# A change to a kernel

A Trainium2 kernel in raw Bass. Each change is traced through the code before it is run; then its result is given, and at the end why.

## The inputs

From the reference program:

~~~python
D_MODEL = 1024
BATCH = 1
SEQ = 256
DEPTH = 1
HEAD_DIM = 64
N_HEADS_A = 8
N_KV_A = 2
GQA_GROUP = N_HEADS_A // N_KV_A
N_HEADS_B = 8
WIDTH_A = N_HEADS_A * HEAD_DIM
WIDTH_B = N_HEADS_B * HEAD_DIM
KV_WIDTH_A = N_KV_A * HEAD_DIM
IN_WIDTH = WIDTH_A + 2 * KV_WIDTH_A + 3 * WIDTH_B
D_FF = 2816
CONV_WIDTH = 3
GRID_W = 64
ROPE_THETA = 10000.0
ROPE_AXIS_DIM = HEAD_DIM // 2
Q_BLOCK = 128
DIL_BLOCK = 64
DILATED_PATTERNS = ((128, 1), (512, 4), (2048, 16))
NORM_EPS = 1e-6
NEG_INF = -1e30
DEPTH_2 = 2
CTX_LEN = 256
ATT_HEADS = 8
ATT_HEAD_DIM = 64
ATT_QK_DIM = ATT_HEADS * 2 * ATT_HEAD_DIM
ATT_V_DIM = ATT_HEADS * 2 * ATT_HEAD_DIM
ROPE_BASE = 10000.0
ROPE_PAIRS = ATT_HEAD_DIM // 4
SSD_D_INNER = 2 * D_MODEL
SSD_HEAD_DIM = 64
SSD_HEADS = SSD_D_INNER // SSD_HEAD_DIM
SSD_GROUPS = 8
SSD_STATE = 128
SSD_CONV = 5
SSD_CHUNK = 128
SSD_CONV_DIM = SSD_D_INNER + 2 * SSD_GROUPS * SSD_STATE
D_FF_2 = 4 * D_MODEL
N_BRANCH = 2
N_MOD = 6
_drawn_inputs = setup_inputs
def setup_inputs(seed=0):
    out = dict(first_inputs(seed))
    for name, value in second_inputs(seed + 1).items():
        if name != "x":
            out[name + "_2"] = value
    return out
def setup_inputs(seed=0):
    import zlib
    import numpy as np
    out = dict(_drawn_inputs(seed))
    spreads = {}
    factors = {'conv_b': 4.52,
     'norm_mix_g_2': 4.553,
     'conv_b_2': 8.0,
     'ssd_d_2': 8.0,
     'ssd_norm_g_2': 7.683,
     'lambda_q1_2': 4.79,
     'lambda_k1_2': 8.0,
     'lambda_q2_2': 8.0,
     'lambda_k2_2': 8.0,
     'attn_subln_g_2': 8.0}
    for name, (base, spread) in spreads.items():
        noise = np.random.default_rng([zlib.crc32(name.encode()), seed]).standard_normal(out[name].shape)
        drawn = base * np.exp(spread * noise) if base else spread * noise
        out[name] = __import__('jax').numpy.asarray(drawn.astype(out[name].dtype))
    for name, factor in factors.items():
        out[name] = (out[name] * factor).astype(out[name].dtype)
    return out
~~~

## The kernel

This version passes the check below. Parts that the changes do not touch are left out, as marked.

~~~python
from contextlib import ExitStack, contextmanager
import numpy as np
import concourse.bass as bass
from concourse import mybir
F32 = mybir.dt.float32
F32R = mybir.dt.float32r
ALU = mybir.AluOpType
ACT = mybir.ActivationFunctionType
AX = mybir.AxisListType
P = 128
SEQ = 256
T = 2 * SEQ
D = 1024
KT = D // P
LT = SEQ // P
TT = T // P
HD = 64
# ... lines 18 to 22 left out
SSD_IN = 2048
GROUPS = 8
# ... lines 25 to 28 left out
HIDT = HID // P
YT = SSD_IN // P
N_MOD = 48
SLOTS = 4
SLAB = 2048
# ... lines 34 to 36 left out
    ident = (i == j).astype(np.float32)
    heads = (i // HD == j // HD).astype(np.float32)
    ones = np.ones((P, P), np.float32)
# ... lines 40 to 57 left out
    cols = [ident, heads, ones, turn(16), turn(32),
            (i > j), (i < j), (i <= j), (i >= j),
            np.cos(ang1), np.sin(ang1), np.cos(ang2), np.sin(ang2)]
# ... lines 61 to 69 left out
    def skip(self, sem, k=1):
        self.n[sem.name] = self.n.get(sem.name, 0) + k
# ... lines 72 to 76 left out
    def made(self, sem, k=1):
        self.skip(sem, k)
        return sem, k
    def need(self, sem, k=1):
        self.skip(sem, k)
        return sem, self.value(sem)
# ... lines 83 to 96 left out
def two_blocks(nc, a, const, out):
    with ExitStack() as ctx:
# ... lines 99 to 102 left out
        PS = ctx.enter_context(nc.psum_tensor("PS", [P, 8, 512], F32))
        n_const = const.shape[1]
        K = sb("constants", [P, n_const])
        AT, n_work = {}, 0
        with ExitStack() as plain:
# ... lines 108 to 112 left out
            xT = work("xT", KT, T)
            hT = work("hT", KT, T)
# ... lines 115 to 129 left out
        ident, heads, ones, turn1, turn2, t_gt, t_lt, t_le, t_ge = (
# ... lines 131 to 137 left out
        rows, pieces = {}, []
# ... lines 139 to 162 left out
        V = sb("V", [P, n_rows])
# ... lines 164 to 175 left out
        mod = sb("mod", [P, N_MOD, 2])
# ... lines 177 to 180 left out
        hgate = sb("hgate", [P, KT, 2])
        eps = sb("eps", [P, 1])
        spare = sb("spare", [P, 1])
        stat = sb("stat", [P, 256])
# ... lines 185 to 198 left out
        dve_freed = sem("dve_freed")
        turned = sem("turned")
        turned_freed = sem("turned_freed")
        fence = sem("fence")
        act_step = sem("act_step")
# ... lines 204 to 209 stand in the diff
            sem, ("head_sq", "head_ms", "head_rms", "head_normed", "rot_ready", "rot_done"))
        s_ready, max_ready, p_ready, a_ready, t_ready, at_ready, o_ready, o_done = map(
            sem, ("s_ready", "max_ready", "p_ready", "a_ready", "t_ready", "at_ready", "o_ready", "o_done"))
        y_squared, y_summed, tok_rms, tok_scaled = map(sem, ("y_squared", "y_summed", "tok_rms", "tok_scaled"))
        conv_mid, taps_done, gate_act = map(sem, ("conv_mid", "taps_done", "gate_act"))
        dt_abs, dt_exp, dt_one, dt_ln, dta_ready, dec_ready, dec_exp = map(
            sem, ("dt_abs", "dt_exp", "dt_one", "dt_ln", "dta_ready", "dec_ready", "dec_exp"))
        conv_tanh, chan_ready, z_tanh = map(sem, ("conv_tanh", "chan_ready", "z_tanh"))
        dta_rounded, dta_split = map(sem, ("dta_rounded", "dta_split"))
# ... lines 219 to 230 left out
        relu_ready, squared = map(sem, ("relu_ready", "squared"))
        gated, out_ready, stored = map(sem, ("gated", "out_ready", "stored"))
# ... lines 233 to 239 left out
        def aside(buf, cols):
# ... lines 241 to 271 left out
        x_back = [view(big2, KT * T, KT, T), view(big2, KT * T, KT, SEQ)]
        y_diag = view(K, 9 * P, TT, P)
# ... lines 274 to 277 left out
        gate_at = [slabs_at("big2"), [AT["big1"] + 2 * SLAB, AT["big1"] + 3 * SLAB] + slabs_at("big2")]
        mlp_at = [slabs_at("mid_o"), slabs_at("mid_a") + [AT["mid_o"] + SLAB, AT["mid_o"]]]
        first_mlp = [[AT["big1"] + 2 * SLAB, AT["big1"] + 3 * SLAB], mlp_at[1][0:2]]
        out_sq = [view(big1, 0, KT, T), view(mid_v, SLAB, KT, SEQ)]
# ... lines 282 to 340 left out
        def _(sp):
# ... lines 342 to 353 left out
            sp.dma_start(xin[:, LT:TT, :], a["ctx_2"][0].rearrange("(t p) d -> p t d", p=P)).then_inc(x_loaded, 16)
# ... lines 355 to 485 left out
        def _(pe):
# ... lines 487 to 528 left out
            def split_weights(hi_at, lo_at, kt, width, k, place=None):
                s, n = slab[0] % SLOTS, splits[0]
                hi_at = hi_at if place is None else [place]
# ... lines 532 to 536 left out
            def to_features(n, rhs, cols, freed, kt=KT, width=256, halves=1, loads=1, body=None,
# ... lines 538 to 540 left out
                body = body or SLOTS * halves
                def work(j, i):
# ... lines 543 to 547 left out
                    half = j % halves
# ... lines 549 to 593 left out
            def to_tokens(n, width, n_tok, freed, parts=None, hi_at=None, after=None):
                ring_begin(freed)
                def work(j, i):
# ... lines 597 to 601 left out
                    for t in range(n_tok):
                        b = tile[0] % 4
                        ring_wait(freed)
                        for k in range(KT):
                            for n_pass, (x, w) in enumerate(passes):
                                mm = pe.matmul(PS[:, b, 0:width], x[:, k, t * P:(t + 1) * P], w[:, k, :],
# ... lines 608 to 611 left out
                        if after:
                            after(j * n_tok + t)
                bodies(n, SLOTS, work, [(tile_ready, SLOTS * n_tok), (freed, SLOTS * n_tok)]
                       + [(q, 16) for q in slot_loaded] + [(split_ready, SLOTS)] * (parts is not None))
# ... lines 616 to 624 stand in the diff
                    if k >= first and half == halves - 1:
                        for done in range(0 if k == first else k - 1, k):
                            mean_square(done, sq, cols)
                return after
            def rows(n=1):
                return lambda: pe.wait_ge(*c.need(lo_ready, n))
# ... lines 631 to 693 left out
            def turn_weights(u, n, src=None):
                if src is None:
                    src = amat[:, u % 2, :]
# ... lines 697 to 738 left out
            to_features(4, lambda k: mix1[:, k, :], SEQ, dve_freed, after=one_behind(hT, SEQ))
            mean_square(KT - 1, hT, SEQ)
            c.skip(scaled, KT)
            to_features(FFT, lambda k: hm_hi[1][:, k, :], SEQ, dve_freed, loads=2, body=FFT, row_ready=rows(), aside=2,
                        rest=lambda k: hm_lo[:, k, 0:SEQ], hi_at=up_at, lo_at=up_rest_at)
            splits[0] = 0
# ... lines 745 to 751 stand in the diff
                in_parts = dict(rest=lambda k: h_lo[:, k, 0:q_cols], hi_at=mix_at[l])
                hi = lambda k: h_hi[:, k, 0:q_cols]
                to_features(4, hi, q_cols, act_freed, row_ready=rows(), first_at=first_q[l], **in_parts)
                to_features(4, lambda k: h_hi[:, k, :], T, act_freed, rest=lambda k: h_lo[:, k, :], hi_at=mix_at[l])
                def rotate(n):
                    src = qT[l] if n < KT else kT
                    if n >= 4:
                        pe.wait_ge(*c.need(rot_done))
                    pe.matmul(PS[:, 4 + n % 4, 0:SEQ], turn2, src[:, n % KT, 0:SEQ], start=True, stop=True)\
# ... lines 761 to 818 left out
                to_features(4, lambda k: att_hi[l][:, k, :], q_cols, dve_freed, rest=lambda k: att_lo[l][:, k, :],
                            hi_at=mix_at[l], after=decay_sums)
# ... lines 821 to 827 left out
                def product(n, parts=range(2)):
# ... lines 829 to 831 left out
                    if parts[0] == 0:
# ... lines 833 to 835 left out
                        if freed_before[n]:
                            pe.wait_ge(*c.need(dve_freed, freed_before[n]))
                    width = P if q < 2 else 256
# ... lines 839 to 946 left out
                def skip_gate(j, rows=range(KT)):
                    s, b = (s0 + j) % SLOTS, j % 3
                    if rows[0] == 0:
# ... lines 950 to 953 left out
                        elif freed_before[j]:
                            pe.wait_ge(*c.need(dve_freed, freed_before[j]))
# ... lines 956 to 999 left out
                for f in range(YT):
# ... lines 1001 to 1003 left out
                turn_end()
                pe.wait_ge(*c.need(act_freed, 3))
                to_features(KT, lambda k: y_hi[l][:, k, :], q_cols, dve_freed, kt=YT, width=P,
# ... lines 1007 to 1014 stand in the diff
                hid_parts = dict(rest=lambda k: hid_lo[l][:, k, :], hi_at=mlp_at[l])
                h_of, hid_of = lambda k: hm_hi[l][:, k, :], lambda k: hid_hi[l][:, k, :]
# ... lines 1017 to 1024 stand in the diff
                                after=one_behind(hT, SEQ, 2))
            mean_square(KT - 1, hT, SEQ)
            turn_begin()
            for b in range(2):
                pe.wait_ge(*c.need(scaled, 4))
                for t in range(LT):
                    turn([hT[:, 4 * b + k, t * P:(t + 1) * P] for k in range(4)])
        @block.scalar
        def _(act):
            c = Counts(act)
            tile, bank4, fences = [0], [0], [0]
            for n, p0, m, src in pieces:
                act.dma_start(vstage[p0:p0 + m, n, :], src).then_inc(vec_loaded, 16)
            for name in ("qa_norm_g", "qb_norm_g", "ka_norm_g", "kb_norm_g"):
                r = rows[name]
                for e in range(2):
                    act.dma_start(vstage[r % P:r % P + 1, r // P, e * HD:(e + 1) * HD],
                                  a[name].rearrange("(a b) -> a b", a=1)).then_inc(vec_loaded, 16)
            def stage():
                act.drain().then_inc(*c.made(fence))
                fences[0] += 1
                act.wait_ge(fence, 4 * fences[0])
            def norm(cols):
                for k in range(KT):
                    act.activation(hT[:, k, 0:cols], xT[:, k, 0:cols], ACT.Square).then_inc(*c.made(squares))
# ... lines 1050 to 1057 stand in the diff
                    act.activation(spare[:, 0:1], eps[:, 0:1], ACT.Sqrt)
                act.activation(sq[:, k, 0:cols], xT[:, k, 0:cols], ACT.Square).then_inc(*c.made(squares))
            def round_first(slabs, n, at):
                act.wait_ge(*slab_loaded[slabs[n]])
                act.activation(view(R, at[n], SLAB), ring[:, slabs[n] % SLOTS, :], ACT.Copy).then_inc(*c.made(round_ready))
            def unload(dst, cols, func=ACT.Copy, scale=1.0):
                b = tile[0] % 4
                tile[0] += 1
                act.wait_ge(*c.need(tile_ready))
                act.activation(dst, PS[:, b:b + 1, 0:cols], func, scale=scale).then_inc(*c.made(act_freed))
            def unloads(n, dst, cols, func=ACT.Copy, scale=1.0):
                with c.loop(n // 4, [(tile_ready, 4), (act_freed, 4)]) as i:
                    for j in range(4):
                        unload(dst(i * 4 + j), cols, func, scale)
# ... lines 1072 to 1084 left out
            def turned_to(dst, n, gain=None, freed=turned_freed):
# ... lines 1086 to 1090 left out
                else:
                    act.activation(dst, PS[:, b, 0:n], ACT.Copy, scale=gain).then_inc(*c.made(freed))
# ... lines 1093 to 1102 left out
            for e, name in enumerate(("c_2", "c_ctx_2")):
                act.activation(craw[:, :, e], V[:, rows[name]:rows[name] + KT], ACT.Copy).then_inc(*c.made(act_step))
            act.wait_ge(*c.sofar(act_step))
            act.activation(ctan[:, :, :], craw[:, :, :], ACT.Tanh, scale=0.5).then_inc(*c.made(cond_tanh))
# ... lines 1107 to 1109 left out
            def unload_head(j):
# ... lines 1111 to 1113 left out
                act.activation(sq1[:, j, :], PS[:, b, 0:SEQ], ACT.Square).then_inc(*c.made(head_sq))
                act.activation(raw1[:, j, :], PS[:, b, 0:SEQ], ACT.Copy).then_inc(*c.made(act_freed))
            def head_roots(n):
                act.wait_ge(*c.need(head_ms))
                act.activation(sq1[:, 2 * n:2 * n + 2, :], PS[:, 4 + n % 4, :].rearrange("p (a b) -> p a b", a=2), ACT.Sqrt,
                               scale=1.0 / HD, bias=eps[:, 0:1]).then_inc(*c.made(head_rms))
# ... lines 1120 to 1134 left out
            def exp1(u):
# ... lines 1136 to 1138 left out
                for e in range(2):
                    src = PS[:, 2 * (u % 2) + e, 0:SEQ] if UNITS1[u][0] == "A" else atmp[:, u % 2, e * SEQ:(e + 1) * SEQ]
                    ins = act.activation(prob[:, u % 2, e * SEQ:(e + 1) * SEQ], src, ACT.Exp,
                                         bias=stat[:, 2 * u + e:2 * u + e + 1], accum_out=stat[:, 64 + 2 * u + e:65 + 2 * u + e])
                    if e:
                        ins.then_inc(*c.made(p_ready))
# ... lines 1145 to 1158 left out
            for t in range(LT):
                for e in range(2):
                    act.activation(junk[:, 0:512], o1[:, t, e * 512:(e + 1) * 512], ACT.Square,
                                   accum_out=stat[:, 128 + 2 * t + e:129 + 2 * t + e]).then_inc(*c.made(act_step))
                    act.wait_ge(*c.sofar(act_step))
            act.activation(stat[:, 136:140], stat[:, 128:132], ACT.Sqrt, scale=1.0 / 512, bias=eps[:, 0:1])\
# ... lines 1165 to 1169 left out
            ups = up_slabs
            downs = range(first_slab["down"], first_slab["down"] + 2 * KT)
            for k in range(KT):
                square_of_tile(k, hT, SEQ)
                if k in (3, 5):
                    round_slab(ups, k // 2 - 1, up_at)
            root(SEQ)
            for k in range(KT):
                act.wait_ge(*c.need(scaled))
                act.activation(hm_hi[1][:, k, :], PS[:, 5 + k % 3, 0:SEQ], ACT.Copy).then_inc(*c.made(hi_ready))
            round_slab(ups, 2, up_at)
            c.skip(lo_ready, KT)
            tile0 = tile[0]
            def taps(j):
                for e in range(2):
                    b = (tile0 + 2 * j + e) % 4
                    act.wait_ge(*c.need(tile_ready))
                    act.activation(cv1[:, j % 2, e, :], PS[:, b, 0:SEQ], ACT.Identity, scale=col("conv_w", 44 + 22 * e + j),
                                   bias=col("conv_b", 22 * e + j)).then_inc(*c.made(conv_mid))
# ... lines 1189 to 1202 left out
            for l in range(LAYERS):
                halves = 2 if l == 0 else 1
                q_cols = halves * SEQ
                ny = len(y_chunks(l))
                s0 = first_slab["q", l]
                a0 = first_slab["attn_o", l]
                slabs = [*range(s0, s0 + 16), *range(a0, a0 + 4)]
                if l == 0:
                    square_of_tile(6, hT, T)
                    round_first(slabs, 0, first_q[l])
                    square_of_tile(7, hT, T)
                    root(T)
                    round_first(slabs, 1, first_q[l])
                else:
                    for k in range(KT):
                        if k >= KT - 2:
                            round_first(slabs, k - KT + 2, first_q[l])
                        square_of_tile(k, hT, T)
                    root(T)
                    round_slab(slabs, 2, mix_at[l])
                act.wait_ge(*c.need(mods_ready))
                for k in range(KT):
                    halves_of = [slice(e * SEQ, (e + 1) * SEQ) for e in range(2)]
                    act.wait_ge(*c.need(scaled, 2))
                    for e, r in enumerate(halves_of):
                        act.activation(hT[:, k, r], PS[:, 5 + k % 3, r], ACT.Identity, bias=mod[:, k, e:e + 1])
                    for e, r in enumerate(halves_of):
                        ins = act.activation(h_hi[:, k, r], PS[:, 5 + k % 3, r], ACT.Identity, bias=mod[:, k, e:e + 1])
                    ins.then_inc(*c.made(hi_ready))
# ... lines 1232 to 1257 left out
                act.dma_start(aside(x_aside, q_cols), xT[:, :, 0:q_cols]).then_inc(*c.made(put_aside, 16))
                units = units2(l)
                def exp2(u):
# ... lines 1261 to 1265 left out
                    for e in range(2):
                        act.activation(prob[:, u % 2, e * T:e * T + nk], PS[:, 2 * (u % 2) + e, 0:nk], ACT.Exp,
                                       bias=stat[:, 2 * u + e:2 * u + e + 1],
                                       accum_out=stat[:, 64 + 2 * u + e:65 + 2 * u + e]).then_inc(*c.made(p_ready))
                def sum_squares(u):
                    h, t = units[u]
                    act.wait_ge(*c.need(o_done))
                    act.wait_ge(*c.sofar(act_step))
                    act.activation(rms[:, 0:P], o2[:, t, h * P:(h + 1) * P], ACT.Square,
                                   accum_out=stat[:, 192 + t * HEADS + h:193 + t * HEADS + h]).then_inc(*c.made(act_step))
# ... lines 1276 to 1286 left out
                act.activation(stat[:, 224:224 + ny * HEADS], stat[:, 192:192 + ny * HEADS], ACT.Sqrt, scale=1.0 / P,
                               bias=eps[:, 0:1]).then_inc(*c.made(tok_rms))
# ... lines 1289 to 1305 left out
                act.activation(dtx[2][:, :, :], dtx[1][:, :, :], ACT.Exp, scale=-1.0).then_inc(*c.made(dt_exp))
                for k in range(KT // 2):
                    act.activation(hs_hi[:, k, :], hT[:, k, :], ACT.Copy).then_inc(*c.made(hi_ready))
                act.wait_ge(*c.need(dt_one))
                act.activation(dtx[4][:, :, :], dtx[3][:, :, :], ACT.Ln).then_inc(*c.made(dt_ln))
                for k in range(KT // 2, KT):
                    act.activation(hs_hi[:, k, :], hT[:, k, :], ACT.Copy).then_inc(*c.made(hi_ready))
# ... lines 1313 to 1315 left out
                for t in range(TT):
# ... lines 1317 to 1321 left out
                    if t == 0:
                        act.wait_ge(*c.need(dve_freed, KT // 2))
                        act.dma_start(aside(merged_aside, q_cols)[:, 0:KT // 2, :], merged[l][:, 0:KT // 2, :])\
                            .then_inc(*c.made(half_aside[0], 16))
                act.wait_ge(*c.need(dve_freed, KT // 2))
# ... lines 1327 to 1336 left out
                def middle(g, p, j):
# ... lines 1338 to 1340 left out
                    act.activation(chans[l][p][:, j, 0:cols], PS[:, j % 3, 0:cols], ACT.Identity, scale=V[:, bass.ds(g * st + (cw + 64 + off), 1)],
                                   bias=V[:, bass.ds(g * st + (cb + off), 1)]).then_inc(*c.made(conv_mid))
                def tanh_of(p, j):
                    cols = cols_of(j)
                    act.wait_ge(*c.need(dve_freed))
# ... lines 1346 to 1349 left out
                def gate_of_z(p, b):
                    act.wait_ge(*c.need(tile_ready))
                    act.activation(sz[p][:, 2 * b:2 * b + 2, :], PS[:, (4 + b) % 3, :].rearrange("p (t n) -> p t n", t=2), ACT.Tanh,
                                   scale=0.5).then_inc(*c.made(z_tanh))
# ... lines 1354 to 1366 left out
                def segments(g, t):
                    for d, mask in enumerate((t_le, t_ge)):
                        for r in range(GH):
                            h = 32 * d + g * GH + r
                            for n in range(2):
                                act.activation(seg_parts[d][n][:, r * P:(r + 1) * P], mask, ACT.Copy,
                                               scale=dta_parts[n][:, t, h:h + 1]).then_inc(*c.made(seg_in))
                def squares_of(g, done=act_step):
                    for t in range(ny):
# ... lines 1376 to 1378 left out
                        act.activation(squares_out, yg[:, t, bass.ds(g * GW, GW)], ACT.Square,
                                       accum_out=stat[:, bass.ds(g + (128 + t * GROUPS), 1)]).then_inc(*c.made(done))
# ... lines 1381 to 1385 left out
                def skip_gate(j):
                    act.wait_ge(*c.need(tile_ready))
                    act.activation(gs[:, j, 0:q_cols], PS[:, j % 3, 0:q_cols], ACT.Tanh, scale=0.5).then_inc(*c.made(act_freed))
                def turn_of(g, p, last=None, first=False):
                    after = g + 1 < GROUPS
# ... lines 1391 to 1492 left out
                act.dma_start(x_back[l], aside(x_aside, q_cols)).then_inc(*c.made(taken_back, 16))
# ... lines 1494 to 1497 left out
                act.dma_start(back[l], aside(merged_aside, q_cols)).then_inc(*c.made(taken_back, 16))
                passed(KT)
                for k in range(KT):
                    if l:
                        round_slab(slabs, 4 + k, gate_at[l])
# ... lines 1503 to 1505 left out
                c.skip(dve_freed, KT)
                s0 = first_slab["mlp", l]
                slabs = range(s0, s0 + HIDT)
                for k in range(KT):
                    square_of_tile(k, out_sq[l], q_cols)
                    if k in (3, 5):
                        round_first(slabs, k // 2 - 1, first_mlp[l])
                root(q_cols)
                if l == 0:
                    round_first(slabs, 2, [None, None, *mlp_at[l]])
                for k in range(KT):
                    act.wait_ge(*c.need(scaled, halves))
                    for e in range(halves):
                        r = slice(e * SEQ, (e + 1) * SEQ)
                        act.activation(hm_hi[l][:, k, r], PS[:, 5 + k % 3, r], ACT.Identity, bias=mod[:, 24 + k, e:e + 1])\
# ... lines 1521 to 1524 left out
                def square(n):
# ... lines 1526 to 1528 left out
                    act.activation(PS[:, b, 0:q_cols], PS[:, b, 0:q_cols], ACT.Square).then_inc(*c.made(squared))
                    act.wait_ge(*c.sofar(squared))
                    act.activation(hid_hi[l][:, n:n + 1, :], PS[:, b:b + 1, 0:q_cols], ACT.Copy).then_inc(*c.made(hi_ready))
# ... lines 1532 to 1540 left out
                else:
# ... lines 1542 to 1550 left out
                    for n in range(3 + HIDT // 2, HIDT):
                        round_slab(slabs, n, mlp_at[l])
                        k, half = divmod(n - HIDT // 2 - 5, 2)
                        if k >= 0 and half == 0:
                            square_of_tile(k, hT, SEQ)
            for k in range(6, KT):
                square_of_tile(k, hT, SEQ)
            root(SEQ)
            c.skip(scaled, KT)
            res = view(big2, 0, LT, D)
            for b in range(2):
                for t in range(LT):
                    bk = 4 + bank4[0] % 4
                    bank4[0] += 1
# ... lines 1565 to 1569 left out
        def _(dve):
# ... lines 1571 to 1576 left out
            def settle(sem=None):
                dve.wait_ge(*c.sofar(sem or dve_step))
            def step(ins):
                return ins.then_inc(*c.made(dve_step))
            def bc(ap, n, axis=2):
                return ap.unsqueeze(2).broadcast_to([P, ap.shape[1], n])
            def bc_mid(ap, n):
                return ap.unsqueeze(1).broadcast_to([P, n, ap.shape[1]])
# ... lines 1585 to 1592 stand in the diff
                        dve.wait_ge(*taken[k - 3])
                    for e in range(-(-cols // SEQ)):
                        r = slice(e * SEQ, (e + 1) * SEQ)
                        dst = PS[:, 5 + k % 3, r] if rest else hT[:, k, r]
                        dve.scalar_tensor_tensor(out=dst, in0=xT[:, k, r], scalar=gain(k, e), in1=rstd[:, r],
# ... lines 1598 to 1605 left out
                tile[0] += n
            def next_tile():
                b = tile[0] % 4
# ... lines 1609 to 1614 stand in the diff
                bank4[0] += 1
                dve.wait_ge(*c.need(hi_ready))
                dve.scalar_tensor_tensor(out=lo, in0=PS[:, b, 0:n], scalar=gain, in1=hi, op0=ALU.mult, op1=ALU.subtract)\
# ... lines 1618 to 1639 left out
            dve.memset(eps[:, :], EPS).then_inc(*c.made(vec_ready))
            dve.wait_ge(small_loaded, 16 * 9 * LAYERS)
            for l in range(LAYERS):
                for n in range(2):
# ... lines 1644 to 1646 left out
                    ins = dve.reduce_sum(lam_s[:, 2 * l + n:2 * l + n + 1], pr, AX.X)
                    if l == LAYERS - 1 and n == 1:
                        ins.then_inc(*c.made(lam_sum))
# ... lines 1650 to 1686 left out
            for n in range(3):
                dve.wait_ge(*c.need(rot_ready))
                t2 = rot1[:, n, :].rearrange("p (a b) -> p a b", a=2)
                src = raw1[:, 2 * n:2 * n + 2, :]
# ... lines 1691 to 1693 left out
                dve.tensor_tensor(src, src, t2, ALU.add).then_inc(*c.made(rot_done))
# ... lines 1695 to 1697 left out
            def max1(u):
                kind, hp, q = UNITS1[u]
                dve.wait_ge(*c.need(s_ready))
                if kind == "A":
                    src = PS[:, 2 * (u % 2):2 * (u % 2) + 2, 0:SEQ]
                else:
# ... lines 1704 to 1710 left out
                    src = atmp[:, u % 2, :].rearrange("p (a b) -> p a b", a=2)
                dve.tensor_reduce(stat[:, 2 * u:2 * u + 2], src, AX.X, ALU.max, negate=True).then_inc(*c.made(max_ready))
            def weights1(u):
# ... lines 1714 to 1717 left out
                src = prob[:, u % 2, 0:T]
                dst = amat[:, u % 2, :]
                rs = stat[:, 64 + 2 * u:66 + 2 * u]
                if kind == "A":
                    dve.reciprocal(stat[:, 160 + 2 * u:162 + 2 * u], rs).then_inc(*c.made(a_ready))
                else:
                    for e in range(2):
                        r = slice(e * SEQ, (e + 1) * SEQ)
                        ins = dve.scalar_tensor_tensor(out=dst[:, r], in0=src[:, r], scalar=1.0, in1=times_seen[q],
                                                       op0=ALU.mult, op1=ALU.mult, accum_out=rs[:, e:e + 1])
                        if e:
                            ins.then_inc(*c.made(a_ready))
                    settle(a_ready)
                    step(dve.reciprocal(stat[:, 160 + 2 * u:162 + 2 * u], rs))
            def out1(u):
# ... lines 1733 to 1735 left out
                dve.tensor_tensor(o1[:, q, c0:c0 + 2 * HD].rearrange("p (a b) -> p a b", a=2),
                                  PS[:, 7, 0:2 * HD].rearrange("p (a b) -> p a b", a=2),
                                  bc(stat[:, 160 + 2 * u:162 + 2 * u], HD), ALU.mult).then_inc(*c.made(o_done))
# ... lines 1739 to 1755 left out
            for t in range(LT):
                for e in range(2):
                    h = o1[:, t, e * 512:(e + 1) * 512]
                    dve.tensor_scalar(h, h, stat[:, 144 + 2 * t + e:145 + 2 * t + e], None, ALU.mult).then_inc(*c.made(tok_scaled))
            for k in range(KT):
                b = next_tile()
                dve.tensor_tensor(xT[:, k, 0:SEQ], xT[:, k, 0:SEQ], PS[:, b, 0:SEQ], ALU.add).then_inc(*c.made(dve_freed))
# ... lines 1763 to 1796 left out
            for l in range(LAYERS):
# ... lines 1798 to 1915 left out
                def taps(g, p, j):
# ... lines 1917 to 1922 left out
                    for n, d in enumerate((-2, -1, 1, 2)):
# ... lines 1924 to 1930 left out
                        else:
                            ins.then_inc(*c.made(dve_freed))
                def silu(p, j):
# ... lines 1934 to 1936 left out
                    dve.scalar_tensor_tensor(out=h, in0=ctanh[j % 2][:, 0:cols], scalar=1.0, in1=h,
                                             op0=ALU.add, op1=ALU.mult).then_inc(*c.made(chan_ready))
                def gate_of_z(p, b):
# ... lines 1940 to 1942 left out
                    dve.scalar_tensor_tensor(out=h, in0=h, scalar=1.0, in1=PS[:, (4 + b) % 3, :].rearrange("p (t n) -> p t n", t=2),
                                             op0=ALU.add, op1=ALU.mult).then_inc(*c.made(dve_freed))
# ... lines 1945 to 1959 left out
                def starts(g):
# ... lines 1961 to 1964 left out
                    for n in range(1, 3):
                        settle()
                        for d, order in enumerate((F_STATES, B_STATES)):
                            for r in range(GH):
                                e, m = 128 + 32 * d + g * GH + r, slice(r * HD, (r + 1) * HD)
                                ins = dve.scalar_tensor_tensor(out=hin[:, 3 * d + n, m], in0=hin[:, 3 * d + n - 1, m],
                                                               scalar=edec[:, order[n], e:e + 1], in1=st[3 * d + n][:, m],
                                                               op0=ALU.mult, op1=ALU.add)
                                if n == 2:
                                    ins.then_inc(*c.made(hin_ready))
# ... lines 1975 to 2048 left out
                for t in range(ny):
                    dve.tensor_scalar(y_diag[:, t, :], ident, stat[:, 192 + t:193 + t], None, ALU.mult).then_inc(*c.made(tok_scaled))
# ... lines 2051 to 2056 left out
                for k in range(KT):
                    b = next_tile()
                    g = gs[:, k, 0:q_cols]
                    m = back[l][:, k, :]
                    dve.scalar_tensor_tensor(out=g, in0=g, scalar=1.0, in1=PS[:, b, 0:q_cols], op0=ALU.add, op1=ALU.mult)\
                        .then_inc(*c.made(dve_freed))
                    settle(dve_freed)
                    dve.tensor_tensor(m, m, g, ALU.add).then_inc(*c.made(gated))
# ... lines 2065 to 2071 stand in the diff
                            r = slice(e * SEQ, (e + 1) * SEQ)
                            ins = dve.scalar_tensor_tensor(out=xT[:, k, r], in0=PS[:, b, r], scalar=gate_of(k, e), in1=src[:, k, r],
# ... lines 2074 to 2080 stand in the diff
                        r = slice(e * SEQ, (e + 1) * SEQ)
                        dve.scalar_tensor_tensor(out=hm_lo[:, k, r], in0=PS[:, 5 + k % 3, r], scalar=mod[:, 24 + k, e:e + 1],
                                                 in1=hm_hi[l][:, k, r], op0=ALU.add, op1=ALU.subtract)\
                            .then_inc(*c.made(lo_ready))
                norm(lambda k, e: amlp[:, k, e:e + 1], q_cols, rest_of_mlp)
                def relu_of():
                    b = next_tile()
                    h = PS[:, b, 0:q_cols]
# ... lines 2089 to 2101 left out
                    rest_of_hidden(n_tiles - 1, b0)
                if l == 0:
                    for half in range(2):
# ... lines 2105 to 2111 stand in the diff
                    add_gated(lambda k, e: mod[:, 40 + k, e:e + 1])
            norm(lambda k, e: col("final_norm_g_2", k), SEQ)
        @block.gpsimd
        def _(pool):
# ... lines 2116 to 2136 left out
            def rest_in_place(s, hi_at, lo_at, size):
                raw, hi, lo = ring[:, s, :], view(R, hi_at, size), view(R, lo_at, size)
                for r in in_pieces(size):
                    ins = pool.tensor_tensor(lo[:, r], raw[:, r], hi[:, r], ALU.subtract)
                ins.then_inc(*c.made(split_ready))
# ... lines 2142 to 2148 left out
            def split(slabs, hi_at):
                def one(q, i, slope, free_slope):
# ... lines 2151 to 2157 left out
                    for r in in_pieces(SLAB):
                        ins = pool.tensor_tensor(hi[:, r], raw[:, r], ones[:, 0:1].broadcast_to([P, 512]), ALU.mult)
                    ins.then_inc(*c.made(pool_step))
# ... lines 2161 to 2163 left out
                body, turns = min(4, len(slabs)), len(slabs) // 4
# ... lines 2165 to 2181 left out
            for l in range(LAYERS):
# ... lines 2183 to 2214 left out
                def group(g, first=False):
                    nxt, after = g + 1 < GROUPS, g + 2 < GROUPS
# ... lines 2217 to 2310 left out
~~~

## The check

Each version is built for the chip and then run in the instruction-level simulator with its race detector on. The run must end, and the outputs must be finite and agree with the reference within bounds. A version can fail by a data race, a semaphore race, a deadlock, NaN or inf, wrong values, a read of memory that it has not written, or a refusal by the build. The simulator fills memory that was never written with NaN and refuses most reads of bytes that still belong to an earlier tile.

## Change 1, to the kernel above

~~~diff
--- before.py
+++ after.py
@@ -204,6 +204,7 @@
         dve_step = sem("dve_step")
         pool_step = sem("pool_step")
         squares, mean_sq, rms_ready, scaled = map(sem, ("squares", "mean_sq", "rms_ready", "scaled"))
+        sq_summed, rms_diag, rms_spread = map(sem, ("sq_summed", "rms_diag", "rms_spread"))
         vec_ready, lam_sum, lam_exp, cond_tanh, cond_ready, mods_ready = map(
             sem, ("vec_ready", "lam_sum", "lam_exp", "cond_tanh", "cond_ready", "mods_ready"))
         head_sq, head_ms, head_rms, head_normed, rot_ready, rot_done = map(
@@ -616,9 +617,33 @@
                 ring_end(freed)
             def mean_square(k, sq, cols):
                 pe.wait_ge(*c.need(squares))
-                mm = pe.matmul(PS[:, 4, 0:cols], ones, sq[:, k, 0:cols], start=(k == 0), stop=(k == KT - 1))
+                if cols == T:
+                    mm = sums_by_token(k, sq, k == 0)
+                else:
+                    mm = pe.matmul(PS[:, 4, 0:cols], ones, sq[:, k, 0:cols], start=(k == 0), stop=(k == KT - 1))
                 if k == KT - 1:
                     mm.then_inc(*c.made(mean_sq))
+                    if cols == T:
+                        spread_rms()
+            def sums_by_token(k, sq, first):
+                for t in range(TT):
+                    mm = pe.matmul(PS[:, 4, t:t + 1], sq[:, k, t * P:(t + 1) * P], ones[:, 0:1], start=first and t == 0,
+                                   stop=(k == KT - 1 and t == TT - 1))
+                return mm
+            def spread_rms():
+                for t in range(TT):
+                    pe.wait_ge(*c.need(rms_diag))
+                    mm = pe.matmul(PS[:, 4, t * P:(t + 1) * P], ones, y_diag[:, t, :], start=True, stop=True)
+                mm.then_inc(*c.made(rms_spread))
+            def mean_of_sums(sq):
+                pe.wait_ge(*c.need(sq_summed))
+                sums_by_token(0, sq, True)
+                c.skip(squares, KT - 2)
+                for k in (KT - 2, KT - 1):
+                    pe.wait_ge(*c.need(squares))
+                    mm = sums_by_token(k, sq, False)
+                mm.then_inc(*c.made(mean_sq))
+                spread_rms()
             def one_behind(sq, cols, halves=1, first=1):
                 def after(n):
                     k, half = divmod(n, halves)
@@ -745,7 +770,10 @@
             to_features(2 * KT, lambda k: ffn_hi[:, k, :], SEQ, dve_freed, kt=FFT // 2, width=P, halves=2, body=2 * KT,
                         rest=lambda k: ffn_lo[:, k, :], hi_at=down_at, after=one_behind(hT, T, 2))
             for l in range(LAYERS):
-                mean_square(KT - 1, hT, T)
+                if l == 0:
+                    mean_square(KT - 1, hT, T)
+                else:
+                    mean_of_sums(hT)
                 c.skip(scaled, 2 * KT)
                 n_half = 2 if l == 0 else 1
                 q_cols = n_half * SEQ
@@ -1007,8 +1035,11 @@
                             rest=lambda k: y_lo(l, k), hi_at=gate_at[l])
                 c.skip(gated, KT)
                 to_features(4, lambda k: merged_hi[l][:, k, :], q_cols, dve_freed, rest=lambda k: merged_lo[l][:, k, :],
-                            hi_at=gate_at[l], row_ready=rows(), aside=2, after=one_behind(out_sq[l], q_cols, first=2))
-                mean_square(KT - 1, out_sq[l], q_cols)
+                            hi_at=gate_at[l], row_ready=rows(), aside=2, after=one_behind(out_sq[l], q_cols, first=2) if l else None)
+                if l == 0:
+                    mean_of_sums(out_sq[l])
+                else:
+                    mean_square(KT - 1, out_sq[l], q_cols)
                 c.skip(scaled, n_half * KT)
                 first_row = dict(row_ready=rows(n_half), first_at=first_mlp[l], aside=4 if l == 0 else 2)
                 h_parts = dict(rest=lambda k: hm_lo[:, k, 0:q_cols], hi_at=mlp_at[l])
@@ -1017,8 +1048,7 @@
                 if l == 0:
                     for half in range(2):
                         to_features(HIDT // 4, h_of, T, lo_ready, **h_parts, **(first_row if half == 0 else {}))
-                        to_features(KT, hid_of, T, dve_freed, kt=YT, width=P, body=KT, **hid_parts,
-                                    after=one_behind(hT, T) if half else None)
+                        to_features(KT, hid_of, T, dve_freed, kt=YT, width=P, body=KT, **hid_parts)
                 else:
                     to_features(HIDT // 2, h_of, SEQ, lo_ready, **h_parts, **first_row)
                     to_features(2 * KT, hid_of, SEQ, dve_freed, kt=YT, width=P, halves=2, body=2 * KT, **hid_parts,
@@ -1050,8 +1080,8 @@
                 root(cols)
             def root(cols):
                 act.wait_ge(*c.need(mean_sq))
-                act.activation(PS[:, 4, 0:cols], PS[:, 4, 0:cols], ACT.Sqrt, scale=1.0 / D, bias=eps[:, 0:1])\
-                    .then_inc(*c.made(rms_ready))
+                ms, to = (PS[:, 4, 0:TT], stat[:, 204:204 + TT]) if cols == T else (PS[:, 4, 0:cols], PS[:, 4, 0:cols])
+                act.activation(to, ms, ACT.Sqrt, scale=1.0 / D, bias=eps[:, 0:1]).then_inc(*c.made(rms_ready))
             def square_of_tile(k, sq, cols):
                 act.wait_ge(*c.need(dve_freed))
                 if k == KT - 2:
@@ -1585,8 +1615,16 @@
             def norm(gain, cols, rest=None):
                 dve.wait_ge(*c.need(rms_ready))
                 rstd = PS[:, 4, :]
-                step(dve.reciprocal(rstd[:, 0:cols], rstd[:, 0:cols]))
-                settle()
+                if cols == T:
+                    step(dve.reciprocal(stat[:, 208:208 + TT], stat[:, 204:204 + TT]))
+                    settle()
+                    for t in range(TT):
+                        dve.tensor_scalar(y_diag[:, t, :], ident, stat[:, 208 + t:209 + t], None, ALU.mult)\
+                            .then_inc(*c.made(rms_diag))
+                    dve.wait_ge(*c.need(rms_spread))
+                else:
+                    step(dve.reciprocal(rstd[:, 0:cols], rstd[:, 0:cols]))
+                    settle()
                 taken = []
                 for k in range(KT):
                     if rest and k >= 3:
@@ -1609,6 +1647,18 @@
                 tile[0] += 1
                 dve.wait_ge(*c.need(tile_ready))
                 return b
+            def sum_squares(k, sq):
+                if k < 3:
+                    return
+                dve.wait_ge(*c.need(squares, 2 if k == 3 else 1))
+                settle()
+                ins = dve.tensor_tensor(sq[:, 0, :], sq[:, 0, :], sq[:, k - 2, :], ALU.add)
+                if k < KT - 1:
+                    step(ins)
+                else:
+                    ins.then_inc(*c.made(sq_summed))
+                    c.skip(squares, 2)
+            c.skip(squares, 3 * KT)
             bank4 = [KT + -(-n_stage // 4) + KT]
             def rest_of_turned(lo, hi, gain, n):
                 b = 4 + bank4[0] % 4
@@ -2065,7 +2115,7 @@
                     for done in range(k - 1, k if k < KT - 1 else KT):
                         if done >= 0:
                             rest_of(merged_lo[l][:, done, :], back[l][:, done, :], merged_hi[l][:, done, :])
-                def add_gated(gate_of, src=xT):
+                def add_gated(gate_of, src=xT, sq=None):
                     for k in range(KT):
                         b = next_tile()
                         for e in range(halves):
@@ -2074,7 +2124,9 @@
                                                            op0=ALU.mult, op1=ALU.add)
                             if e == halves - 1:
                                 ins.then_inc(*c.made(dve_freed))
-                add_gated(lambda k, e: hgate[:, k, e:e + 1], x_back[l])
+                        if sq:
+                            sum_squares(k, sq)
+                add_gated(lambda k, e: hgate[:, k, e:e + 1], x_back[l], None if l else out_sq[l])
                 def rest_of_mlp(k):
                     dve.wait_ge(*c.need(hi_ready, halves))
                     for e in range(halves):
@@ -2105,7 +2157,7 @@
                         hidden(YT)
                         if half:
                             mods_of_mix(1)
-                        add_gated(lambda k, e: mod[:, 40 + k, e:e + 1])
+                        add_gated(lambda k, e: mod[:, 40 + k, e:e + 1], xT, hT if half else None)
                         settle(dve_freed)
                 else:
                     hidden(HIDT)
~~~

### Trace

1. The diff, in order.
   - New semaphores `sq_summed`, `rms_diag`, `rms_spread`.
   - PE `mean_square`: for `cols == T` it calls `sums_by_token` (bank 4, columns 0..3) and, on the last k, `spread_rms` (bank 4, columns 0..511, reading `y_diag`). `mean_of_sums` is new.
   - PE layer loop: layer 0 keeps `mean_square(KT - 1, hT, T)`; layer 1 uses `mean_of_sums(hT)`. The layer 0 MLP norm uses `mean_of_sums(out_sq[0])` and drops its `one_behind`; the half-1 down product drops its own.
   - ACT `root`: for T it reads bank 4 columns 0..3 and writes `stat[:, 204:208]`.
   - DVE `norm`: for T, reciprocal into `stat[:, 208:212]`, four `y_diag` writes, then a wait on `rms_spread`.
   - DVE `sum_squares` and `c.skip(squares, 3 * KT)`; `add_gated` gains `sq`.

2. Arithmetic of `sums_by_token`. `sq[:, k, t*P:(t+1)*P]` is stationary (128 features by 128 tokens) and `ones[:, 0:1]` is moving, so the output is [128 tokens, 1] in column t. Over k this gives each token's sum of squares. `spread_rms` has `ones` stationary and a diagonal moving: out[m, n] = diag[n], the value of token n on every partition. That is the layout `rstd[:, r]` had before.

3. Do the four interleaved groups in bank 4 lose partial sums? `start=first and t == 0` is true once. The Trainium skill's PSUM page says such a matmul clears the written bits of the whole bank over the quadrants written, and later groups on disjoint columns then overwrite on their first touch. At k=0, t=0 clears and writes column 0; t=1,2,3 find clear bits and overwrite; k=1..7 add. Stale data in columns 1..3 is not summed in. In `spread_rms` each `start=True` clears bits, not data, and nothing accumulates, so all 512 columns survive.

4. Bank 4 ordering. PE sums end with `made(mean_sq)`; ACT `root` waits for it, reads 0:4 and increments `rms_ready`. DVE waits for that before the reciprocal and the diagonals. PE writes the bank only after `need(rms_diag)`, so ACT's read is over. DVE reads `rstd` after `dve.wait_ge(*c.need(rms_spread))`, carried by the fourth matmul; matmuls complete in order. The feature tiles use banks 0..3 and the scaled tiles 5..7, so no collision appears.

5. Are the DVE reads inside the new branch ordered? `step(reciprocal)` then `settle()` covers `stat[:, 208:212]`. Each `tensor_scalar` increments `rms_diag`; PE takes four needs of 1, one per t, matching four increments. The operands are SBUF, with a [P, 1] scalar: legal.

6. Columns 204..211 of `stat`. Attention writes `192 + t * HEADS + h`, up to 223 in layer 0, so the ranges overlap. Lifetimes: the norm at the layer top reads 208..211 before `rms_diag`, and PE, `rms_spread`, `scaled` and ACT follow it before `sum_squares(u)` on ACT. The MLP norm comes after that attention's results are consumed. The y statistic uses 192..195. `UNITS1` with 16 units reaches 160+31=191. The width is 256. No live overlap shows in the printed lines.

7. `y_diag = view(K, 9 * P, TT, P)` sits on constants columns 1152..1663. Nine 128-wide blocks precede it; then come cos/sin of `ang1`, which with 256 positions each fill exactly 512. Now it is written already at the layer 0 top norm. Block 1's rotations are long finished: their results pass through attention, the FFN and `dve_freed` before this norm. cos/sin of `ang2` start at 1664 and are untouched. The later `tok_scaled` use rewrites the buffer after PE's spread reads, which `rms_spread` closed; the MLP norm rewrites it after the y product's tiles were consumed by DVE through `tile_ready`.

8. `sum_squares` by hand. k=0,1,2 return. k=3: need 2, adds `sq[1]` into `sq[0]`. k=4: need 1, adds `sq[2]`, after `settle()` on the previous step. k=5 adds 3, k=6 adds 4, k=7 adds `sq[5]` and increments `sq_summed`; skip 2. DVE counts 2+4+2=8 squares per norm. PE sums tile 0 (0..5 folded), skips 6, takes needs for 6 and 7, also 8. Each square enters once, and `start` is only at tile 0.

9. Is the base of DVE's count right? Norms before the first use: block 1 input, block 1 FFN, layer 0 top: 24 = `3 * KT`. The layer 0 MLP then spans 25..32 and half 1 spans 33..40. The MLP norm of layer 1 and the final norm are not waited on by DVE. ACT makes one increment per square. Consistent.

10. Can DVE and ACT block each other? At k=3 DVE wants squares 0,1, which need only `dve_freed` of adds 0,1, already made. At k=7 it wants square 5, needing add 5. For the MLP norm, ACT's `round_first` after squares 3 and 5 waits for slabs whose slots earlier PE tiles free. PE's tile 7 needs only add 3's free, issued before `sum_squares(3)`. For the layer 1 top, ACT issues all squares at the start of layer 1, with roundings before 6 and 7 only; the DVE chain stops at 5. The removed `one_behind(hT, T)` made PE wait for square 0 after tile 1, stricter than the present need, so ACT reaches its squares early enough. Lines 1532-1540 are left out, but that old wait bounds them.

11. PE now waits in `spread_rms` for DVE's norm. DVE reaches it from `rms_ready`, which needs `mean_sq` alone, issued earlier on PE. After half 1 DVE has `settle(dve_freed)` of its own increments. No cycle. Whether something precedes the norm at the start of DVE's layer 0 is in left-out lines 1798 on.

12. Write hazards on `sq[:, 0]`: DVE writes after ACT's square (squares wait); PE reads after `sq_summed`, itself behind the settled steps. ACT's later overwrite of `hT` follows `scaled`, hence `mean_sq`. `out_sq[0]` ends at 4096 = 2*SLAB in `big1`, below `first_mlp`. The test `if sq:` sees an access pattern or tensor, or None; a plain object is true.

13. Other calls: SEQ norms take the old branches in all three engines. The MLP norm has q_cols 512 = T in layer 0, agreeing on PE, ACT and DVE; layer 1 is 256 everywhere. The extra `dve_step` increments are made through `step` and counted by `settle()`; no printed line of another engine waits on `dve_step`.

14. Weighing: no fault found. The riskiest new access is DVE's in-place add to `sq[:, 0]` beside ACT's squares and PE's read; `dve.wait_ge(*c.need(squares, 2 if k == 3 else 1))` and `pe.wait_ge(*c.need(sq_summed))` close it. The remaining risk is unseen use of `stat` 204..211 or of the overlaid constants. The forecast is a pass.

Verdict before the run: it passes the check (chance of passing: 84 in 100).

### Result

The version passed the check. It also gave the right result on a Trainium2 chip.

## Why change 1 passed

A near version produced NaN or inf:

~~~text
NonfiniteError: dt.float32@big2_set:[[8192, 128], [1, 256]]_acted has 11220 nonfinite elements, 34.24072265625%
~~~

From that version to this one (the hunks that bear on the fault; 9 others are left out):

~~~diff
--- before.py
+++ after.py
@@ -1047,8 +1077,15 @@
             def norm(cols):
                 for k in range(KT):
-                    act.activation(hT[:, k, 0:cols], xT[:, k, 0:cols], ACT.Square, scale=D ** -0.5).then_inc(*c.made(squares))
+                    act.activation(hT[:, k, 0:cols], xT[:, k, 0:cols], ACT.Square).then_inc(*c.made(squares))
+                root(cols)
+            def root(cols):
+                act.wait_ge(*c.need(mean_sq))
+                ms, to = (PS[:, 4, 0:TT], stat[:, 204:204 + TT]) if cols == T else (PS[:, 4, 0:cols], PS[:, 4, 0:cols])
+                act.activation(to, ms, ACT.Sqrt, scale=1.0 / D, bias=eps[:, 0:1]).then_inc(*c.made(rms_ready))
             def square_of_tile(k, sq, cols):
                 act.wait_ge(*c.need(dve_freed))
-                act.activation(sq[:, k, 0:cols], xT[:, k, 0:cols], ACT.Square, scale=D ** -0.5).then_inc(*c.made(squares))
+                if k == KT - 2:
+                    act.activation(spare[:, 0:1], eps[:, 0:1], ACT.Sqrt)
+                act.activation(sq[:, k, 0:cols], xT[:, k, 0:cols], ACT.Square).then_inc(*c.made(squares))
             def round_first(slabs, n, at):
                 act.wait_ge(*slab_loaded[slabs[n]])
@@ -1167,4 +1204,5 @@
                 if k in (3, 5):
                     round_slab(ups, k // 2 - 1, up_at)
+            root(SEQ)
             for k in range(KT):
                 act.wait_ge(*c.need(scaled))
@@ -1204,4 +1242,5 @@
                     round_first(slabs, 0, first_q[l])
                     square_of_tile(7, hT, T)
+                    root(T)
                     round_first(slabs, 1, first_q[l])
                 else:
@@ -1210,4 +1249,5 @@
                             round_first(slabs, k - KT + 2, first_q[l])
                         square_of_tile(k, hT, T)
+                    root(T)
                     round_slab(slabs, 2, mix_at[l])
                 act.wait_ge(*c.need(mods_ready))
@@ -1501,4 +1541,5 @@
                     if k in (3, 5):
                         round_first(slabs, k // 2 - 1, first_mlp[l])
+                root(q_cols)
                 if l == 0:
                     round_first(slabs, 2, [None, None, *mlp_at[l]])
@@ -1545,4 +1586,5 @@
             for k in range(6, KT):
                 square_of_tile(k, hT, SEQ)
+            root(SEQ)
             c.skip(scaled, KT)
             res = view(big2, 0, LT, D)
@@ -1572,8 +1614,16 @@
                 return ap.unsqueeze(1).broadcast_to([P, n, ap.shape[1]])
             def norm(gain, cols, rest=None):
-                dve.wait_ge(*c.need(mean_sq))
+                dve.wait_ge(*c.need(rms_ready))
                 rstd = PS[:, 4, :]
-                step(dve.tensor_scalar(rstd[:, 0:cols], rstd[:, 0:cols], 1.5, 1.5, ALU.add, ALU.mult))
-                settle()
+                if cols == T:
+                    step(dve.reciprocal(stat[:, 208:208 + TT], stat[:, 204:204 + TT]))
+                    settle()
+                    for t in range(TT):
+                        dve.tensor_scalar(y_diag[:, t, :], ident, stat[:, 208 + t:209 + t], None, ALU.mult)\
+                            .then_inc(*c.made(rms_diag))
+                    dve.wait_ge(*c.need(rms_spread))
+                else:
+                    step(dve.reciprocal(rstd[:, 0:cols], rstd[:, 0:cols]))
+                    settle()
                 taken = []
                 for k in range(KT):
~~~

The change replaces the way 1/rms reaches the norm for 512 columns. The easiest break is a spread scale that is not a reciprocal root, or one read too early. `act.activation(to, ms, ACT.Sqrt, scale=1.0 / D, bias=eps[:, 0:1])` gives the root of each token's mean square. `step(dve.reciprocal(stat[:, 208:208 + TT], stat[:, 204:204 + TT]))` inverts it. PE spreads it with `ones`, and `dve.wait_ge(*c.need(rms_spread))` holds the readers back.

The near version has no root and no reciprocal. It scales the squares by `D ** -0.5` twice over in effect (the square makes it 1/D), then uses `ALU.add, ALU.mult` with 1.5 and 1.5. The factor is 1.5 times (mean square plus 1.5), at least 2.25, and it rises with the input instead of falling. For large inputs such a norm grows roughly as a cube, and the stages after it can multiply that until fp32 overflows. The message fits: 11220 of 128 × 256 = 32768 elements of an activation result are nonfinite. The message does not say in which norm or layer the growth first left the fp32 range. The deciding rule comes from the code: the norm must multiply by the inverse root of the mean square.

The trace in hindsight. The forecast was right. Steps 2 to 5 decided it: the sums by token, the one bit-clearing start of those sums in bank 4, the handshake through `mean_sq`, `rms_ready`, `rms_diag` and `rms_spread`, and the ordered reciprocal. Steps 8 and 9 recount correctly: 2 + 4 + 2 = 8 squares per folded norm, base 24. Step 7 rested on the unprinted definition of `ang1`, and steps 6, 10 and 11 partly on left-out lines. The pass settles the doubts about `stat` columns 204 to 211, the overlaid constants and a cycle. The trace treated the reciprocal only for ordering, though step 2 established the layout it feeds.

To carry over. When the statistic of a norm is computed in a new layout, follow root, reciprocal and spread as one chain on every branch, and check both that the factor is still the inverse root and that each handover has its wait.
